# A change to a kernel

A Trainium2 kernel in Tile. Each change is traced through the code before it is run; then its result is given, and at the end why.

## The inputs

From the reference program:

~~~python
D_MODEL = 1024
BATCH = 1
SEQ = 512
DEPTH = 2
GRID_W = 64
CTX_LEN = 256
N_MIXERS = 3
EPS = 1e-6
N_HEADS = 16
N_KV_HEADS = 4
HEAD_DIM = D_MODEL // N_HEADS
Q_PER_KV = N_HEADS // N_KV_HEADS
QKV_DIM = (N_HEADS + 2 * N_KV_HEADS) * HEAD_DIM
ROPE_THETA = 10000.0
Q_BLOCK = 128
POOL_WINDOWS = (2, 4, 8, 16)
POOL_GROUP = D_MODEL // len(POOL_WINDOWS)
SSM_D_INNER = 2 * D_MODEL
SSM_HEAD_DIM = 64
SSM_HEADS = SSM_D_INNER // SSM_HEAD_DIM
SSM_GROUPS = 4
SSM_HPG = SSM_HEADS // SSM_GROUPS
SSM_STATE = 128
SSM_CONV = 4
SSM_CHUNK = 128
SSM_GN = SSM_GROUPS * SSM_STATE
SSM_CONV_DIM = SSM_D_INNER + 2 * SSM_GN
SSM_IN_DIM = SSM_D_INNER + SSM_CONV_DIM + 2 * SSM_HEADS
DT_MIN = 0.001
DT_MAX = 0.1
MOE_GROUPS = 4
MOE_EXPERTS_PER_GROUP = 8
MOE_EXPERTS = MOE_GROUPS * MOE_EXPERTS_PER_GROUP
MOE_TOPK = 2
MOE_HIDDEN = 512
MOE_BLOCK = 256
N_ATTN_LAYERS = (DEPTH + 2) // N_MIXERS
N_POOL_LAYERS = (DEPTH + 1) // N_MIXERS
N_SSM_LAYERS = DEPTH // N_MIXERS
~~~

The reference program's inputs, by name, type and shape:

~~~text
x: float32 [1, 512, 1024]
c: float32 [1, 1024]
ctx: float32 [1, 256, 1024]
c_ctx: float32 [1024]
w_ada: float32 [2, 1024, 6144]
b_ada: float32 [2, 6144]
norm_mix_g: float32 [2, 1024]
norm_ffn_g: float32 [2, 1024]
final_norm_g: float32 [1024]
attn_w_qkv: float32 [1, 1024, 1536]
attn_w_o: float32 [1, 1024, 1024]
attn_q_norm_g: float32 [1, 64]
attn_k_norm_g: float32 [1, 64]
pool_w: float32 [1, 4, 256, 256]
pool_scale: float32 [1, 1024]
ssm_w_in: float32 [0, 1024, 5184]
ssm_conv_w: float32 [0, 4, 3072]
ssm_conv_b: float32 [0, 3072]
ssm_dt_bias: float32 [0, 2, 32]
ssm_a_log: float32 [0, 2, 32]
ssm_d: float32 [0, 2, 32]
ssm_norm_g: float32 [0, 2048]
ssm_w_out: float32 [0, 2048, 1024]
moe_w_router_group: float32 [2, 1024, 4]
moe_w_router_expert: float32 [2, 1024, 32]
moe_w_gate_up: float32 [2, 32, 1024, 1024]
moe_w_down: float32 [2, 32, 512, 1024]
~~~

## The kernel

This version passes the check below. Parts that the changes do not touch are left out, as marked.

~~~python
from collections import deque
from contextlib import ExitStack
import numpy as np
import concourse.bass as bass
import concourse.tile as tile
from concourse import bacc, mybir
from concourse.bass import ds
from concourse.bass_utils import run_bass_kernel_spmd
F32 = mybir.dt.float32
F32R = mybir.dt.float32r
BF16 = mybir.dt.bfloat16
I32 = mybir.dt.int32
# ... lines 13 to 15 left out
PSUM = bass.MemoryType.PSUM
D = 1024
KD = D // 128
SEQ = 512
# ... lines 20 to 23 left out
HD = 64
# ... lines 25 to 28 left out
NE = 32
# ... lines 30 to 36 left out
EPS = 1e-6
BIG = 1e30
S8_SLOTS = 22
RING = 12
ADA_FIRST = 8
ADA_STEPS = (4, 4, 2, 2)
# ... lines 43 to 49 stand in the diff
for _n, _w in (("ident", 128), ("iota", SEQ), ("tcol", NT), ("w8", EPG), ("w4", NG),
               ("edge", 4 * 16), ("tri", 128), ("cos", NT * HD), ("sin", NT * HD)):
    _C[_n] = (_off, _off + _w)
    _off += _w
NCONST = _off
def make_consts():
    c = np.zeros((128, NCONST), np.float32)
# ... lines 57 to 80 left out
class Stream:
    def __init__(self, nc, pool):
        self.nc, self.pool = nc, pool
        self.todo, self.ready = deque(), deque()
        self.limit = 0
        self.out = 0
    def add(self, src, shape, key=None):
        self.todo.append((src, shape, key))
    def fill(self, limit=None):
        if limit is not None:
            self.limit = limit
        while self.todo and self.out < self.limit:
            src, shape, key = self.todo.popleft()
            t = self.pool.tile(shape, F32, tag="s8", name="wt")
            for z, part in enumerate(src if isinstance(src, list) else [src]):
                self.nc.sync.dma_start(t[:, z] if isinstance(src, list) else t, part)
            self.ready.append((key, t))
            self.out += 1
    def get(self, *key):
        while True:
# ... lines 101 to 104 left out
            self.fill(max(self.limit, self.out + 1))
    def done(self, n=1):
        self.out -= n
        self.fill()
def bcast_rows(ap, n):
    return bass.AP(tensor=ap.tensor, offset=ap.offset, ap=[[0, 128], [1, n]])
# ... lines 111 to 116 left out
class Banks:
    def __init__(self, pool, bufs, names=None):
        self.pool, self.bufs, self.names = pool, bufs, names or {}
    def tile(self, shape, dt, tag=None, name=None, bufs=None):
        tag = self.names.get(tag, tag)
        return self.pool.tile(shape, dt, tag=tag, name=name, bufs=self.bufs[tag])
class Fixed:
    def __init__(self, banks):
        self.tiles = {t: [banks.tile([128, 512], F32, tag=t, name="f" + t) for _ in range(n)] for t, n in banks.bufs.items()}
        self.n = dict.fromkeys(self.tiles, 0)
    def tile(self, shape, dt, tag=None, name=None, bufs=None):
        self.n[tag] += 1
        return self.tiles[tag][self.n[tag] % len(self.tiles[tag])]
class Kernel:
    def __init__(self, tc, a, out, stop=None):
        self.tc, self.nc, self.a, self.out, self.stop = tc, tc.nc, a, out, stop
    def build(self):
        tc, nc, a = self.tc, self.nc, self.a
        with ExitStack() as es:
            self.es = es
            pool = lambda s, name, bufs=1, **k: s.enter_context(tc.tile_pool(name=name, bufs=bufs, **k))
            self.pool = pool
            self.cp = pool(es, "const")
            self.dp = pool(es, "dram", space=bass.MemoryType.DRAM)
            self.sm = pool(es, "small", 2)
            self.s8 = pool(es, "s8", S8_SLOTS)
            es.enter_context(tc.manual_schedule())
            self.load_consts()
            self.plan_stream()
            with ExitStack() as sa:
                self.attention_layer(sa)
            with ExitStack() as sm:
                self.mp = pool(sm, "moe", 1)
# ... lines 150 to 159 stand in the diff
                if self.stop == "pool":
                    return self.dump_x()
                self.route()
                self.final(self.moe(1, self.prepare_final(), self.gained))
    def dump_x(self):
        for j in range(NT):
            self.nc.sync.dma_start(self.out[j * 128:(j + 1) * 128], self.x(j))
    def load_x(self):
        self.xt = [self.big([128, 2, D], F32, "x") for _ in range(2)]
        for j in range(NT):
            self.nc.sync.dma_start(self.x(j), self.a["x"][j * 128:(j + 1) * 128])
    def x(self, j):
        return self.xt[j // 2][:, j % 2]
    def load_consts(self):
# ... lines 174 to 180 left out
        self.xc = self.big([128, NC_, D], F32, "xc")
# ... lines 182 to 191 left out
        self.ones = cp.tile([128, 32], F32, name="ones")
        nc.vector.memset(self.ones, 1.0)
# ... lines 194 to 198 left out
    def gate_biases(self, i, queue):
        for h, m in enumerate((2, 5)):
            queue.dma_start(self.gates[64 * h:64 * h + 64].rearrange("(j c) n -> j c n", c=32)[:, 0],
                              self.a["b_ada"][i, m * D:(m + 1) * D].rearrange("(j n) -> j n", j=2))
# ... lines 203 to 205 left out
    def plan_stream(self):
        a = self.a
        st = self.st = Stream(self.nc, self.s8)
        def ada(i, b, ks=range(KD)):
            for k in ks:
                st.add(a["w_ada"][i][k * 128:(k + 1) * 128, b * 2048:(b + 1) * 2048], [128, 2048], ("ada", i, b, k))
        def qkv(n):
            for h in range(2):
                st.add(a["attn_w_qkv"][h * 512:(h + 1) * 512, n * 512:(n + 1) * 512].rearrange("(k p) n -> p k n", p=128),
# ... lines 215 to 222 left out
        def out(n, h):
            st.add(a["attn_w_o"][:, 4 * h:4 * h + 4, n * 512:(n + 1) * 512], [128, 4, 512], ("out", n, h))
# ... lines 225 to 232 left out
        def up(i, p):
            if p in ENDS:
                for k in range(KD):
                    st.add([rows2(a["moe_w_gate_up"][i, e], k // 2)[:, k % 2] for e in (2 * p, 2 * p + 1)], [128, 2, D])
                return
            for q in range(4):
                for e in (2 * p, 2 * p + 1):
                    st.add(rows2(a["moe_w_gate_up"][i, e], q), [128, 2, D])
        def down(i, p):
            if p == NPAIR - 1:
                for h in range(2):
                    for q in range(2):
                        st.add([rows2(a["moe_w_down"][i, e], q)[:, :, h * 512:(h + 1) * 512] for e in (2 * p, 2 * p + 1)],
                               [128, 2, 2, 512])
                return
            for q in range(2):
                for e in (2 * p, 2 * p + 1):
                    st.add(rows2(a["moe_w_down"][i, e], q), [128, 2, D])
# ... lines 251 to 270 left out
    def ada_part(self):
        nc = self.nc
        k, j = divmod(self.ada_k, 4)
        if j == 0:
            self.ada_w = self.st.get("ada", *self.ada_ib, k)
        nc.tensor.matmul(self.ada_ps[32 * j:32 * j + 32], self.cond[:, k], self.ada_w[:, j * 512:(j + 1) * 512],
                         start=(k == 0), stop=(k == KD - 1), tile_position=(0, 32 * j))
        if j == 3:
            self.st.done()
        self.ada_k += 1
        if self.ada_k == 4 * KD:
            self.ada_rows = self.sm.tile([128, 512], F32, name="ada_rows", bufs=1)
            nc.vector.tensor_copy(self.ada_rows, self.ada_ps)
    def ada_sums(self, i, b, other=()):
        nc = self.nc
        acc = self.big([128, 2048], F32, "acc")
        self.acc.append(acc)
        for k in range(KD):
            w = self.st.get("ada", i, b, k)
            for j in range(4):
                q = slice(j * 512, (j + 1) * 512)
                if k in other:
                    nc.scalar.activation(w[:, q] if k else acc[:, q], w[:, q], AF.Copy, scale=self.cond[:, k, 0:1])
                    if k:
                        nc.gpsimd.tensor_tensor(acc[:, q], acc[:, q], w[:, q], op=ALU.add)
                elif k == 0:
                    nc.vector.tensor_scalar(acc[:, q], w[:, q], self.cond[:, k, 0:1], None, op0=ALU.mult)
                else:
                    nc.vector.scalar_tensor_tensor(acc[:, q], w[:, q], self.cond[:, k, 0:1], acc[:, q], op0=ALU.mult, op1=ALU.add)
                if j == 3:
                    self.st.done()
                yield
    def ada_sums2(self, i, b):
        nc = self.nc
        acc = self.big([128, 2048], F32, "acc")
        self.acc.append(acc)
        for k in range(KD):
            w = self.st.get("ada", i, b, k)
            u, v = slice(0, ADA_CUT), slice(ADA_CUT, 2048)
            if k:
                nc.vector.scalar_tensor_tensor(acc[:, u], w[:, u], self.cond[:, k, 0:1], acc[:, u], op0=ALU.mult, op1=ALU.add)
                nc.scalar.activation(w[:, v], w[:, v], AF.Copy, scale=self.cond[:, k, 0:1])
                nc.gpsimd.tensor_tensor(acc[:, v], acc[:, v], w[:, v], op=ALU.add)
            else:
                nc.vector.tensor_scalar(acc[:, u], w[:, u], self.cond[:, k, 0:1], None, op0=ALU.mult)
                nc.scalar.activation(acc[:, v], w[:, v], AF.Copy, scale=self.cond[:, k, 0:1])
            self.st.done()
            yield
    def ada_total(self, i, b, no_dve=False):
        nc = self.nc
        p = self.bank("tr")
        acc = self.acc.popleft()
        for j in range(4):
            nc.tensor.matmul(p[32 * j:32 * j + 32], self.ones, acc[:, j * 512:(j + 1) * 512], start=True, stop=True,
                             tile_position=(0, 32 * j))
        rows = self.sm.tile([128, 512], F32, name="ada_rows", bufs=1)
        (nc.scalar.copy if no_dve else nc.vector.tensor_copy)(rows, p)
        return lambda: self.ada_place(i, b, rows, no_dve=no_dve)
    def ada_some(self, n):
        for _ in range(n):
# ... lines 331 to 370 left out
    def row_bcast(self, bank, m, g, eng=None):
        nc = self.nc
        for h in range(2):
            j = (0 if m == 2 else 2) + h
            p = bank("tr")
            nc.tensor.matmul(p, self.ident[:, 32 * j:32 * j + 1].to_broadcast([128, 128]), self.gates, start=True, stop=True)
            (nc.scalar.copy if eng is nc.scalar else nc.vector.tensor_copy)(g[:, h * 512:(h + 1) * 512], p)
    def rstd_steps(self, r, ss, first, name):
        nc, sm, n = self.nc, self.sm, r.shape[1]
# ... lines 380 to 389 left out
    def rstd_of(self, ss, n, d, name, fill=None):
        nc, sm = self.nc, self.sm
        v = sm.tile([128, n], F32, name=name + "v")
        nc.vector.tensor_scalar(v, ss, 1.0 / d, EPS, op0=ALU.mult, op1=ALU.add)
        r = sm.tile([128, n], F32, name=name + "r")
        nc.scalar.activation(r, v, AF.Sqrt)
        if fill:
            fill()
        nc.vector.reciprocal(r, r)
        t = sm.tile([128, n], F32, name=name + "t")
        nc.vector.tensor_mul(t, r, r)
        nc.vector.tensor_mul(t, t, v)
        nc.vector.tensor_scalar(t, t, -0.5, 1.5, op0=ALU.mult, op1=ALU.add)
        nc.vector.tensor_mul(r, r, t)
        return r
    def sumsq(self, xs, outs):
        nc = self.nc
        ss = self.sm.tile([128, len(xs)], F32, name="ss")
# ... lines 408 to 415 left out
        return self.s8.tile(shape, dt, tag="s8", name=name)
    def split(self, w, hi, lo, eng=None):
        self.nc.scalar.activation(hi, w, AF.Copy)
        (eng or self.nc.vector).tensor_tensor(lo, w, hi.bitcast(F32), op=ALU.subtract)
    def weight_parts(self, *key, engs=(None,)):
        whl, steps = {}, []
        def step(h, k):
            if k == 0:
                w = self.st.get(*key, h)
                for part in range(2):
                    whl[part, h] = self.big([128, 4, 512], F32R, "whl")
                whl[h] = w
            self.split(whl[h][:, k], whl[0, h][:, k], whl[1, h][:, k], engs[k % len(engs)])
            if k == 3:
                self.st.done()
        return whl, deque(lambda h=h, k=k: step(h, k) for h in range(2) for k in range(4))
# ... lines 432 to 451 left out
    def project(self, s1):
        nc, a, st, pool, sm, ps, ps3 = self.nc, self.a, self.st, self.pool, self.sm, self.ps, self.ps3
# ... lines 454 to 468 left out
        st.limit = 3
# ... lines 470 to 490 left out
        js = (4, 5)
        ss = sm.tile([128, 2], F32, name="ss2")
# ... lines 493 to 509 left out
        def h_make(cond, k):
            tg = f"q{k % 3 + 1}"
            h32 = tp.tile([128, 512], F32, tag=tg, bufs=2, name="h32")
            if cond == 0:
# ... lines 514 to 516 left out
                hi, lo = (hT[z, k // 4][:, k % 4] for z in range(2))
            else:
                hi, lo = (hT[z, 2][:, k:k + 2].rearrange("p k t -> p (k t)") for z in range(2))
# ... lines 520 to 527 left out
        for _ in range(4 * KD):
            self.ada_part()
        whl, work = self.weight_parts("qkv", 2, engs=(nc.vector, nc.gpsimd))
        js = range(NT)
        ss = sm.tile([128, NT], F32, name="ss4")
        for _ in range(4):
            work.popleft()()
        self.ada_end()
        for part in range(2):
# ... lines 537 to 548 left out
        def product(ch, j, whl, half=None):
            p = self.ps3.tile([128, 512], F32, tag="mm", name="pmm")
            if j < NT:
                self.matmul3(p, lambda z, k: hT[z, k // 4][:, k % 4, j * 128:(j + 1) * 128], whl, half=half)
            else:
                self.matmul3(p, lambda z, k: hT[z, 2][:, k, (j - NT) * 128:(j - NT + 1) * 128], whl, half=half)
            return p
        def turned(ch, j, p, meanwhile):
# ... lines 557 to 565 left out
            ss = sm.tile([128, nh], F32, name=f"ssh{nh}")
# ... lines 567 to 573 left out
            q2 = tp.tile([128, 8, HD], F32, name="q2", bufs=2)[:, :nh]
# ... lines 575 to 577 left out
            q3 = tp.tile([128, 8, HD], F32, name="q3", bufs=2)[:, :nh]
            nc.vector.tensor_tensor(q3, q1, tab[:, 0, j][:, None, :].to_broadcast([128, nh, HD]), op=ALU.mult)
            return ch, j, q3, q2
        def parted(ch, j, q3, q2, eng=nc.vector):
            if q2 is not None:
                q = q3 if eng is nc.vector else rest[:, 128:128 + 8 * HD].rearrange("p (h d) -> p h d", d=HD)
                eng.tensor_tensor(q, q3, q2, op=ALU.add)
                q3 = q
            hl = ap.tile([128, 8, 2, HD], F32R, name="hl")
            if eng is nc.gpsimd:
                eng.tensor_copy(hl[:, :, 0], q3)
                eng.tensor_tensor(hl[:, :, 1], q3, hl[:, :, 0].bitcast(F32), op=ALU.subtract)
            elif ch < 2:
                self.split(q3, hl[:, :, 0], hl[:, :, 1])
            else:
                self.split(q3[:, :, None, :].to_broadcast([128, NKV, 2, HD]), hl[:, :NKV], hl[:, NKV:])
            return ch, j, hl
        def place(ch, j, hl):
            tok = slice(j * 128, (j + 1) * 128)
            if self.kT is None:
                self.kT = [self.big([128, 2, NKEY], F32R, "kT") for _ in range(4)]
            if ch < 2 and j == 0:
                self.qT[ch] = [self.big([128, 4, SEQ], F32R, "qT") for _ in range(2)]
            for h4 in range(2):
                pt = self.ps3.tile([128, 512], F32R, tag="tr", name="pqt")
                for h in range(4):
                    nc.tensor.transpose(pt[:, h * 128:(h + 1) * 128], hl[:, 4 * h4 + h].rearrange("p a d -> p (a d)"), ident_r)
                if ch < 2:
                    later.append((self.qT[ch][h4][:, :, tok], pt.rearrange("p (h t) -> p h t", h=4)))
                else:
                    for kp in range(2):
                        later.append((self.kT[2 * kp + h4][:, :, tok],
                                      pt[:, kp * 256:(kp + 1) * 256].rearrange("p (h t) -> p h t", h=2)))
        later = []
        def placed():
            while later:
                nc.scalar.activation(*later.pop(0), AF.Copy)
# ... lines 615 to 628 left out
        def others(n, work):
            def meanwhile():
                if n - 2 in P2:
                    P3[n - 2] = parted(*P2.pop(n - 2))
                if work:
                    work.popleft()()
# ... lines 635 to 638 left out
            if work:
                work.popleft()()
            while P3:
                place(*P3.pop(min(P3)))
# ... lines 643 to 647 left out
        work = deque()
        for n, (ch, j) in enumerate(seq):
            if n in (0, 6, 10):
                while work:
                    work.popleft()()
                whl, (nxt, work) = whl if n == 0 else nxt, self.weight_parts("qkv", 0 if n == 0 else 1) if n < 10 else (None, deque())
            half = {1: lambda: chunks((3, 4, 5), range(3))}.get(n)
            P1[n] = ch, j, product(ch, j, whl, half)
# ... lines 656 to 660 left out
            others(n, work if n != 1 else None)
        N = len(seq)
# ... lines 663 to 665 left out
        hl = parted(*P2.pop(N - 1), nc.gpsimd)
        self.last = lambda: (place(*hl), placed())
        nc.scalar.activation(sm.tile([128, 1], F32, name="warm", bufs=1), self.ones[:, 0:1], AF.Exp)
        self.ada_some(ADA_FIRST)
    def attend(self):
        nc, st, sm, ps, ps3 = self.nc, self.st, self.sm, self.ps, self.ps3
# ... lines 672 to 674 left out
        def scores(n):
            kp, qt, gp, kvl = steps[n]
            P[n] = self.pp.tile([128, 2, NKEY], F32, name="P")
            for g in range(2):
                s = S[n, g] = ps3.tile([128, 1024], F32, tag="S", name="S")
                for n0, n1 in ((0, 512), (512, NKEY)):
                    for part in range(2):
                        nc.tensor.matmul(s[:, n0:n1], self.qT[kp][kvl][:, 2 * gp + g, qt * 128:(qt + 1) * 128],
                                         self.kT[2 * kp + part][:, kvl, n0:n1], start=(part == 0), stop=(part == 1))
                m = mx[n, g] = sm.tile([128, 1], F32, name="mx", bufs=4)
                nc.vector.tensor_reduce(m, s[:, :NKEY], axis=AX, op=ALU.max, negate=True)
        def expo(n):
            _, _, gp, kvl = steps[n]
            if n % 4 == 0:
                total[n // 4] = sm.tile([128, 4, 2], F32, name="total")
# ... lines 690 to 701 left out
        def values(n, cs):
            kp, qt, gp, _ = steps[n]
# ... lines 704 to 710 left out
            if gp == 1 and cs[-1] == NK - 1:
                over.append(n // 4)
        def divided(q):
            kp, qt = divmod(q, NT)
            hl = self.ohl[kp, qt // 2][:, :, :, qt % 2 * 128:(qt % 2 + 1) * 128]
            t = R.pop(q)
            nc.vector.tensor_tensor(t[:, 0], o.pop(q), t[:, 1], op=ALU.mult)
            self.split(t[:, 0].rearrange("p (g t) -> p g t", g=4), hl[:, 0], hl[:, 1], nc.gpsimd)
        def inverse(q):
            s = total.pop(q)
            nc.vector.reciprocal(s, s)
            t = self.ap.tile([128, 2, 512], F32, tag="hl", name="on") if q < 7 else self.pp.tile([128, 2, NKEY], F32, name="P")[:, :, :512]
# ... lines 723 to 726 left out
            r = ps.tile([128, 512], F32, tag=("ada", "o")[q % 2], name="r")
            for g in range(4):
                nc.tensor.transpose(r[:, g * 128:(g + 1) * 128], t[:, 0, g * 128:(g + 1) * 128], self.ident)
            nc.scalar.copy(t[:, 1], r)
        self.ssh = [sm.tile([128, NT], F32, name=f"ssx{h}", bufs=1) for h in range(2)]
        def half_square(j):
# ... lines 733 to 739 stand in the diff
                if n % 8 == 0:
                    self.ohl[n // 16, n // 8 % 2] = self.big([128, 2, 4, SEQ // 2], F32R, "ohl")
                scores(n)
            if n % 4 == 0 and 0 < n <= N:
                inverse(n // 4 - 1)
            if 0 < n <= N:
# ... lines 746 to 748 left out
            if n < N:
                expo(n)
                for _ in range(int(n not in ADA_REST) if n < 24 else 1 + n % 2):
                    next(sums[n // 12])
# ... lines 753 to 767 left out
            if n == N - 9:
                w1, work = self.weight_parts("out", 0, engs=(nc.gpsimd,))
            if N - 9 < n < N:
                st.limit = 2
                work.popleft()()
            if n in ADA_TOTALS:
                place = self.ada_total(*ADA_TOTALS[n])
# ... lines 775 to 782 stand in the diff
            if n == N - 3:
# ... lines 784 to 800 stand in the diff
        self.w2, self.sums = w2, sums[2]
    def norm_attended(self):
        nc, st, sm, mp, pm, w2 = self.nc, self.st, self.sm, self.mp, self.pm, self.w2
        self.norm_begin()
        self.route_begin()
        r, t = [], {}
        n = 0
        def turn(j, h):
            nonlocal n
            p = self.bank("tr")
            for k in range(4):
                nc.tensor.transpose(p[:, k * 128:(k + 1) * 128], self.x(j)[:, (4 * h + k) * 128:(4 * h + k + 1) * 128], self.ident)
            t[j, h] = mp.tile([128, 512], F32, tag="scat" if n % 3 else "aT", name="xT", bufs=2 if n % 3 else 1)
            n += 1
            nc.scalar.copy(t[j, h], p)
        def add(j, p):
            sl = slice(512, 1024)
            u = mp.tile([128, 512], F32, name="act")
            nc.vector.tensor_mul(u, p, self.gw[:, 0, sl])
# ... lines 820 to 839 stand in the diff
        def product(j, ks, p):
# ... lines 841 to 910 stand in the diff
        p = self.ps3.tile([128, 512], F32, tag="S", name="po")
        self.matmul3(p, lambda z, k: self.ohl[k // 4, j // 2][:, z, k % 4, j % 2 * 128:(j % 2 + 1) * 128], whl)
        return p
    def out_add(self, n, j, p):
        nc = self.nc
# ... lines 916 to 922 stand in the diff
        p = self.bank("tr")
        self.wr = lambda k: dst[:, k * (NG + NE):k * (NG + NE) + 128]
        for k in range(KD):
            nc.tensor.matmul(p[:, :128], B[:, k:k + 1].to_broadcast([128, 128]), self.wr(k), start=(k == 0), stop=(k == KD - 1))
        m = p[:, 128:128 + 2 * KD].rearrange("p (z q k) -> p z k q", z=2, k=2)
# ... lines 928 to 934 left out
        self.bw = self.sm.tile([128, NG + NE], F32, name="bw", bufs=1)
# ... lines 936 to 938 left out
    def norm_begin(self):
        self.parts = [[], []]
        self.L = self.sm.tile([128, NT, NG + NE], F32, name="L", bufs=1)
        self.lg = self.bank("lg")
    def norm_high(self, j, r):
        if j % 2 == 0:
            for z in range(2):
                self.parts[z].append(self.big([128, 2, D], F32R, "xnp"))
        hi, lo = (self.parts[z][j // 2][:, j % 2] for z in range(2))
        self.nc.scalar.activation(in_two(hi), by_two(self.x(j)), AF.Copy, scale=r)
        return hi, lo
    def norm_low(self, j, r, hi, lo, k):
        self.nc.vector.scalar_tensor_tensor(in_two(lo)[:, :, k], by_two(self.x(j))[:, :, k], r, in_two(hi.bitcast(F32))[:, :, k],
                                            op0=ALU.mult, op1=ALU.subtract)
    def split_norm(self, j, r, y=None):
        nc = self.nc
        hi, lo = self.norm_high(j, r)
        if y is None:
            for k in range(2):
                self.norm_low(j, r, hi, lo, k)
        else:
            nc.scalar.activation(in_two(y), by_two(self.x(j)), AF.Copy, scale=r)
            nc.gpsimd.tensor_tensor(lo, y, hi.bitcast(F32), op=ALU.subtract)
# ... lines 962 to 982 left out
    def choose(self, js):
        v = self.nc.vector
        n = js.stop - js.start
        b = lambda z, m: z.unsqueeze(len(z.shape)).to_broadcast(list(z.shape) + [m])
        L, og, both, le = self.L[:, js], self.og[:, js], self.both[:, js], self.le[:, js]
        def first(oh, src, best, order, m):
# ... lines 989 to 993 left out
            s = self.best[:, js]
# ... lines 995 to 997 left out
        v.tensor_reduce(self.m4[:, js], G, axis=AX, op=ALU.max)
        first(og, G, self.m4[:, js], self.w4, NG)
# ... lines 1000 to 1002 left out
        for c in range(2):
            top, oh8 = self.top[c][:, js], self.oh8[c][:, js]
            v.tensor_reduce(top, le, axis=AX, op=ALU.max)
            first(oh8, le, top, self.w8, EPG)
            if c == 0:
                v.scalar_tensor_tensor(le, oh8, -BIG, le, op0=ALU.mult, op1=ALU.add)
        two = self.two[:, js]
        v.tensor_add(two, self.oh8[0][:, js], self.oh8[1][:, js])
        self.spread(self.M, two, js)
    def spread(self, to, of, js):
        n = js.stop - js.start
        self.nc.vector.tensor_tensor(to[:, js].rearrange("p j (g e) -> p j g e", g=NG),
                                     of[:, :, None, :].to_broadcast([128, n, NG, EPG]),
                                     self.og[:, js].unsqueeze(3).to_broadcast([128, n, NG, EPG]), op=ALU.mult)
    def rank(self, js):
        nc, pr = self.nc, self.pr
        for j in js:
# ... lines 1020 to 1022 left out
        q = slice(js.start, js.stop)
        flat = lambda z: z.rearrange("p a b -> p (a b)")
        nc.vector.scalar_tensor_tensor(flat(self.rk[:, q]), pr[:, js.start * NE:js.stop * NE], 1.0, flat(self.M[:, q]), op0=ALU.add,
                                       op1=ALU.mult)
    def fullest_of(self):
        nc, pr = self.nc, self.pr
# ... lines 1029 to 1034 stand in the diff
        self.route_begin()
# ... lines 1036 to 1041 stand in the diff
        G, top = self.L[:, :, 0:NG], self.top
        pg = t([NT, NG], "pg")
        v.tensor_tensor(pg, G, self.m4[:, :, None].to_broadcast([128, NT, NG]), op=ALU.subtract)
        nc.scalar.activation(pg, pg, AF.Exp)
        gate = t([NT], "gate")
        v.tensor_reduce(gate, pg, axis=AX, op=ALU.add)
# ... lines 1048 to 1061 left out
    def slots(self):
# ... lines 1063 to 1066 left out
        yield
        pw = pm.tile([128, 512], F32, tag="c", name="pw")
        tmp = t([NT, NE], "tmp")
        for c in range(2):
# ... lines 1071 to 1073 left out
            ro = mp.tile([128, NT, 128], F32R, tag="scat", name="ro", bufs=2)
# ... lines 1075 to 1079 left out
            yield
# ... lines 1081 to 1083 left out
        sl = t([3, NE], "sl")
        v.tensor_copy(sl.rearrange("p a b -> p (a b)"), pw[:, :3 * NE])
        self.sinv, self.sw = t([NPAIR], "sinv"), t([NPAIR], "sw")
        for e in range(2):
            q = slice(64 * e, 64 * e + 64)
            v.tensor_copy(self.sinv[q], sl[q, 0, e::2])
            v.tensor_tensor(self.sw[q], sl[q, 1, e::2], sl[q, 2, e::2], op=ALU.add)
    def gather(self, i, k, OH, n, xe):
        nc, pm = self.nc, self.pm
        p = pm.tile([128, 512], F32, tag="t" if k % 2 else "ga", name="pga")
        z = 0
        for j in range(NT):
            for part in range(2):
                nc.tensor.matmul(p[:, :n], self.parts[part][j // 2][:, j % 2, k * 128:(k + 1) * 128], OH[:, j], start=(z == 0),
                                 stop=(z == 2 * NT - 1))
                z += 1
        self.modulated(i, k, p[:, :n], xe)
    def modulated(self, i, k, p, xe):
        nc = self.nc
        A, B = self.AB2[i][:, :KD], self.AB2[i][:, KD:]
        if k % 2:
            nc.vector.tensor_scalar(xe, p, A[:, k:k + 1], B[:, k:k + 1], op0=ALU.mult, op1=ALU.add)
        else:
            nc.scalar.activation(xe, p, AF.Identity, bias=B[:, k:k + 1], scale=A[:, k:k + 1])
    def up(self, xe, off, weights, after=lambda k: None):
# ... lines 1109 to 1111 left out
        for k in range(KD):
            w = weights(k)
            for h, p in enumerate((pg, pu)):
                for e in range(2):
                    nc.tensor.matmul(p[64 * e:64 * e + 64], xe(k)[:, off + 64 * e:off + 64 * e + 64],
# ... lines 1117 to 1130 left out
    def down(self, aT, weights, w, gf, after=lambda k: None):
        nc, mp, pm = self.nc, self.mp, self.pm
        py = [pm.tile([128, 512], F32, tag="y", name="py") for _ in range(2)]
# ... lines 1134 to 1140 left out
        y = self.big([128, 2, D], F32R, "y")
# ... lines 1142 to 1151 left out
    def scatter(self, inv):
        P = self.mp.tile([128, SEQ], F32R, name="scat", bufs=2)
        self.nc.vector.tensor_scalar(P, self.iota, inv, None, op0=ALU.is_equal)
        return P
    def combine(self, P, y, h, tags=("c",)):
        nc, pm = self.nc, self.pm
        def unit(j):
            p = pm.tile([128, 512], F32, tag=tags[j % len(tags)], name="pc")
            for part in range(2):
                nc.tensor.matmul(p, P[:, j * 128:(j + 1) * 128], y[:, part], start=(part == 0), stop=(part == 1))
# ... lines 1162 to 1164 left out
    def last_down(self, aT, w, gf, inv, after):
        nc, mp, pm, st = self.nc, self.mp, self.pm, self.st
        ss = [self.sm.tile([128, NT], F32, name=f"sq{h}") for h in range(2)]
        P = self.scatter(inv)
        py = [pm.tile([128, 512], F32, tag="y", name="py") for _ in range(2)]
        y = [self.big([128, 2, 512], F32R, "y") for _ in range(2)]
        def products(h, q):
            wd = st.get()
# ... lines 1173 to 1176 left out
            st.done()
# ... lines 1178 to 1180 left out
        def added(h, then=None):
            ps = [pm.tile([128, 512], F32, tag=t, name="pc") for t in ("c", "g", "c", "u")]
            for part in range(2):
                for j in range(NT):
                    nc.tensor.matmul(ps[j], P[:, j * 128:(j + 1) * 128], y[h][:, part], start=(part == 0), stop=(part == 1))
            for j in range(NT):
                xs = self.x(j)[:, h * 512:(h + 1) * 512]
                nc.vector.tensor_add(xs, xs, ps[j])
                nc.scalar.activation(mp.tile([128, 512], F32, name="act"), xs, AF.Square, accum_out=ss[h][:, j:j + 1])
                if then:
                    then(j)
# ... lines 1192 to 1199 left out
        nc.vector.tensor_scalar(ss[0], ss[0], 1.0 / D, EPS, op0=ALU.mult, op1=ALU.add)
        r = [self.sm.tile([128, 2], F32, name=f"nr{z}") for z in range(2)]
        steps = [self.rstd_steps(r[z], ss[1][:, 2 * z:2 * z + 2], ss[0][:, 2 * z:2 * z + 2], f"n{z}") for z in range(2)]
        def then(j):
            if j == 2:
                next(steps[0])
        added(1, then)
        def norms():
            next(steps[0])
            next(steps[1])
            for z in range(2):
                if z:
                    next(steps[1])
                for j in range(2):
                    yield 2 * z + j, r[z][:, j:j + 1]
        return norms()
    def overflow(self, i, gf):
        nc, tc, mp, a = self.nc, self.tc, self.mp, self.a
        rko = mp.tile([128, NT, NE], F32, name="r_tmp")
        banks, self.pm = self.pm, Fixed(self.pm)
        pm = self.pm
        wts = self.big([128, 2, D], F32, "wo")
        nc.vector.tensor_copy(rko, self.rk)
        n = nc.values_load(self.fullest[0:1, 0:1], min_val=0, max_val=SEQ, skip_runtime_bounds_check_because="a count of tokens")
        with tc.For_i(CAP, n, CAP):
            nc.vector.tensor_scalar(rko, rko, -float(CAP), None, op0=ALU.add)
            whl = self.shares()
            with tc.For_i(0, NPAIR, 1) as p:
# ... lines 1228 to 1237 left out
                OH = mp.tile([128, NT, 128], F32R, tag="scat", name="OHo", bufs=2)
                for j in range(NT):
                    nc.vector.tensor_tensor(OH[:, j].rearrange("p (e s) -> p e s", e=2),
# ... lines 1241 to 1243 left out
                for j in range(NT):
                    nc.tensor.matmul(pw[:, 0:8], OH[:, j], wp[:, j], start=(j == 0), stop=(j == NT - 1))
# ... lines 1246 to 1251 left out
                xe = self.fw[:, 1].rearrange("p (k n) -> p k n", k=KD)
                for k in range(KD):
                    self.gather(i, k, OH, 128, xe[:, k])
# ... lines 1255 to 1258 left out
                act = self.up(lambda k: xe[:, k], 0, lambda k: load("moe_w_gate_up", k))
# ... lines 1260 to 1264 left out
        self.pm = banks
    def one_hot_tile(self, OH, g, j):
        self.nc.vector.tensor_tensor(OH[:, j].rearrange("p (e s) -> p e s", e=4),
                                     self.iota[:, None, 0:CAP].to_broadcast([128, 4, CAP]),
                                     self.rk[:, j, 4 * g:4 * g + 4, None].to_broadcast([128, 4, CAP]), op=ALU.is_equal)
    def one_hot(self, g):
        OH = self.mp.tile([128, NT, 256], F32R, name="OH")
# ... lines 1272 to 1278 stand in the diff
        def gather(g, k):
            if k == 0:
                xe[g] = self.big([128, KD, 256], F32, "xe")
# ... lines 1282 to 1288 stand in the diff
                t = st.get()
                return t[:, 0], t[:, 1]
            if k % 2 == 0:
                hold[0] = [st.get(), st.get()]
            return hold[0][0][:, k % 2], hold[0][1][:, k % 2]
        def down_weights(k):
            if k % 2 == 0:
                hold[0] = [st.get(), st.get()]
            return hold[0][0][:, k % 2], hold[0][1][:, k % 2]
# ... lines 1298 to 1310 stand in the diff
                OH[g + 1] = self.one_hot(g + 1)
            act = self.up(lambda k: xe[g][:, k], p % 2 * 128, lambda k: up_weights(p, k), after=lambda k: used(p, k))
            for _ in early:
                pass
            turns = [lambda k=k: gather(g + 1, k) for k in range(p % 2 * 4, p % 2 * 4 + 4)] if g + 1 < NPAIR // 2 else []
            for n in range(3):
# ... lines 1317 to 1326 left out
            if p in (NPAIR - 3, NPAIR - 2):
                next(late, None)
            w, inv = self.sw[:, p:p + 1], self.sinv[:, p:p + 1]
            if p == NPAIR - 1:
                nc.scalar.activation(self.sm.tile([128, 1], F32, name="warm", bufs=1), self.rk[:, 0, 0:1], AF.Sqrt)
                return self.last_down(aT, w, gf, inv, then)
            y = self.down(aT, down_weights, w, gf, lambda k: k % 2 and st.done(2))
            P = self.scatter(inv)
            comb = [unit for h in range(2) for unit in self.combine(P, y[h], h)]
    def prepare_pool(self):
        nc, a = self.nc, self.a
        gw = self.gw = self.big([128, 2, D], F32, "gw")
        pw = self.pw = self.big([128, 8, 256], F32, "pw")
        nc.sync.dma_start(gw[:, 1, :NWR], a["w_router"][1])
        self.row_load("pool_scale", lambda h: gw[32 * h:32 * h + 1, 0, :512])
        nc.sync.dma_start(pw, a["pool_w"].rearrange("g (k p) n -> p (g k) n", p=128))
        yield
        for h in range(2):
            row = self.gates[32 * h:32 * h + 1]
            nc.gpsimd.tensor_tensor(row, row, gw[32 * h:32 * h + 1, 0, :512], op=ALU.mult)
        self.row_bcast(self.bank, 2, gw[:, 0])
        for g in range(4):
            nc.gpsimd.tensor_tensor(pw[:, 2 * g:2 * g + 2], pw[:, 2 * g:2 * g + 2],
                                    gw[:, 0, None, g * 256:(g + 1) * 256].to_broadcast([128, 2, 256]), op=ALU.mult)
    def scaled(self, norms, outs):
        nc = self.nc
        engs = nc.vector, None, nc.vector, nc.gpsimd
        for j, r in norms:
            if engs[j] is None:
                nc.scalar.activation(outs[j], self.x(j), AF.Copy, scale=r)
            else:
                engs[j].tensor_scalar(outs[j], self.x(j), r, 0.0, op0=ALU.mult, op1=ALU.add)
    def pool_layer(self, norms):
        nc, mp, pm, st, sm, pw = self.nc, self.mp, self.pm, self.st, self.sm, self.pw
        xn = [self.big([128, 2, D], F32, "xn") for _ in range(2)]
        xnj = [xn[j // 2][:, j % 2] for j in range(NT)]
        self.ada_begin(pm, 1, 2, "ga")
        def ada(n):
            for _ in range(4 * n):
                self.ada_part()
        ada(1)
        self.scaled(norms, xnj)
        PAD = 16
# ... lines 1370 to 1381 left out
        def sums(k, ab, eng):
# ... lines 1383 to 1385 left out
            w, lo, hi = 2, 1, SEQ + 2 * PAD
            while w < WINDOWS[g]:
                o = w // 2
                eng.tensor_tensor(other[:, lo + o:hi - o], c[:, lo:hi - 2 * o], c[:, lo + 2 * o:hi], op=ALU.add)
                c, other, w, lo, hi = other, c, 2 * w, lo + o, hi - o
# ... lines 1391 to 1398 left out
        def project(g):
            ps = []
            for jj in range(2):
# ... lines 1402 to 1406 left out
                ps.append(p)
            return g, ps
        ss = sm.tile([128, NT, 4], F32, name="ss16")
        def added(g, ps):
            q = slice(g * 256, (g + 1) * 256)
            for jj in range(2):
                xs = self.xt[jj][:, :, q]
                nc.vector.tensor_add(xs, xs, ps[jj])
                for j in (2 * jj, 2 * jj + 1):
                    junk = mp.tile([128, 256], F32, name="act")
                    nc.scalar.activation(junk, self.x(j)[:, q], AF.Square, accum_out=ss[:, j, g:g + 1])
        xT = []
        def turn(k, tag, eng):
            if not xT:
                xT.extend(self.big([128, 4, 512], F32, "xT") for _ in range(2))
# ... lines 1422 to 1424 left out
            (nc.scalar.copy if eng is nc.scalar else nc.vector.tensor_copy)(xT[k // 4][:, k % 4], p)
# ... lines 1426 to 1434 left out
        sums(7, ab[7], nc.gpsimd)
        sums(5, ab[5], nc.gpsimd)
        for k in (0, 1):
            sums(k, ab[k], nc.vector)
# ... lines 1439 to 1443 left out
        sums(3, ab[3], nc.gpsimd)
        sums(6, ab[6], nc.vector)
# ... lines 1446 to 1451 left out
        sums(4, ab[4], nc.vector)
# ... lines 1453 to 1456 left out
        sums(2, ab[2], nc.vector)
# ... lines 1458 to 1466 left out
        self.router(1, self.gw[:, 1])
# ... lines 1468 to 1475 left out
        nc.vector.tensor_reduce(st4, ss, axis=AX, op=ALU.add)
# ... lines 1477 to 1491 left out
        self.fw = self.gw
# ... lines 1493 to 1542 left out
~~~

## The check

Each version is built for the chip and then run in the instruction-level simulator with its race detector on. The run must end, and the outputs must be finite and agree with the reference within bounds. A version can fail by a data race, a semaphore race, a deadlock, NaN or inf, wrong values, a read of memory that it has not written, or a refusal by the build. The simulator fills memory that was never written with NaN and refuses most reads of bytes that still belong to an earlier tile. Tile gives a tile its slot at its first write; tiles of one tag take their slots in the order in which the code first writes them, while other ready work may be reordered; a deadlock over slots is found when the kernel is built.

## Change 1, to the kernel above

~~~diff
--- before.py
+++ after.py
@@ -43,7 +43,7 @@
 ADA_REST = (0, 1, 4, 8, 12, 16, 19, 23)
 ADA_TOTALS = {12: (0, 2), 24: (1, 0)}
 ADA_CUT = 1024
-ADA_LAST = (0, 4, 8, 8)
+ADA_LAST = (2, 1, 5, 6, 6, 0, 0)
 ENDS = 0, NPAIR - 1
 _C = {}
 _off = 0
@@ -150,10 +150,10 @@
                 self.pm = Banks(pool(sm, "psmoe", 1, space=PSUM),
                                 {"g": 1, "u": 1, "t": 1, "y": 2, "ga": 1, "c": 2}, {"tr": "y", "lg": "ga"})
                 self.bank = lambda tag: self.pm.tile([128, 512], F32, tag=tag, name="pb")
-                xe = self.norm_attended()
+                xe, later = self.norm_attended()
                 if self.stop == "attn":
                     return self.dump_x()
-                norms = self.moe(0, self.prepare_pool(), first=xe)
+                norms = self.moe(0, self.prepare_pool(), first=xe, later=later)
                 if self.stop == "moe0":
                     return self.dump_x()
                 self.pool_layer(norms)
@@ -733,7 +733,7 @@
             o = self.ap.tile([128, 2, 512], F32, tag="hl", name="ot")
             nc.scalar.activation(o[:, 0], self.x(j)[:, :512], AF.Square, accum_out=self.ssh[0][:, j:j + 1])
         N = len(steps)
-        sums = self.ada_sums2(0, 2), self.ada_sums2(1, 0), self.ada_sums(1, 1, (1, 7))
+        sums = self.ada_sums2(0, 2), self.ada_sums2(1, 0), self.ada_sums(1, 1, (1,))
         out = {}
         for n in range(N + 3):
             if n < N:
@@ -775,8 +775,8 @@
             if n - 1 in ADA_TOTALS:
                 place()
             if n == N - 6:
-                self.row = self.dp.tile([2, 512], F32, name="row")
-                for h in range(2):
+                self.row = self.dp.tile([4, 512], F32, name="row")
+                for h in range(4):
                     nc.sync.dma_start(self.row[h:h + 1], self.gates[32 * h:32 * h + 1])
             if n == N - 4:
                 self.prepare_out()
@@ -784,17 +784,18 @@
                 self.prepare_route()
             if n == N - 1:
                 self.load_x()
-                w2, work = self.weight_parts("out", 1, engs=(nc.gpsimd,))
+                w2, work = self.weight_parts("out", 1)
             if n >= N - 1:
                 out[n - N + 1] = self.out_product(n - N + 1, w1)
             if n >= N:
                 self.out_add(0, n - N, out.pop(n - N))
                 half_square(n - N)
-                for _ in range(3):
+                for _ in range(4):
                     if work:
                         work.popleft()()
                 for _ in range(ADA_LAST[n - N]):
                     next(sums[2])
+        nc.scalar.activation(sm.tile([128, 1], F32, name="warm", bufs=1), self.ones[:, 0:1], AF.Sqrt)
         st.fill(8)
         self.out_add(0, 3, out.pop(3))
         half_square(3)
@@ -820,20 +821,21 @@
             nc.vector.tensor_tensor(self.x(j)[:, sl], self.x(j)[:, sl], u, op=ALU.add)
             u = mp.tile([128, 512], F32, name="act")
             nc.scalar.activation(u, self.x(j)[:, sl], AF.Square, accum_out=self.ssh[1][:, j:j + 1])
-        def norm(j):
+        def norm(j, fill=None):
             ss = sm.tile([128, 1], F32, name="ss1")
             nc.vector.tensor_add(ss, self.ssh[0][:, j:j + 1], self.ssh[1][:, j:j + 1])
-            r.append(self.rstd_of(ss, 1, D, f"n1{j}"))
+            r.append(self.rstd_of(ss, 1, D, f"n1{j}", fill))
         OH = mp.tile([128, NT, 256], F32R, name="OH")
-        banks = {}
+        banks, hl = {}, {}
+        low = lambda j, k: self.norm_low(j, r[j], *hl[j], k)
         def zeros(k, tag):
             banks[k] = pm.tile([128, 512], F32, tag=tag, name="pga")
             nc.tensor.matmul(banks[k], self.tri_b[:, 0:1].to_broadcast([128, 128]), self.ones_b[:, 0:1].to_broadcast([128, 512]),
                              start=True, stop=False)
-        def gather(k, js):
+        def gather(k, js, parts=range(2)):
             for z in range(2):
                 for j in js:
-                    for part in range(2):
+                    for part in parts:
                         nc.tensor.matmul(banks[k][:, z * 256:(z + 1) * 256],
                                          self.parts[part][j // 2][:, j % 2, (k + z) * 128:(k + z + 1) * 128], OH[:, j], start=False,
                                          stop=(z == 1 and j == NT - 1 and part == 1))
@@ -841,70 +843,80 @@
             self.matmul3(p, lambda z, k: self.ohl[k // 4, j // 2][:, z, k % 4, j % 2 * 128:(j % 2 + 1) * 128], w2, ks)
         for j in range(NT):
             p = pm.tile([128, 512], F32, tag="gu"[j % 2], name="po")
-            product(j, range(KD // 2), p)
+            cut = 4 if j == 1 else 3
+            product(j, range(cut), p)
             if j:
                 turn(j - 1, 1)
                 for h in range(2):
                     self.logits(j - 1, h, t.pop((j - 1, h)))
             turn(j, 0)
             if j:
+                hl[j - 1] = self.norm_high(j - 1, r[j - 1])
                 self.add_shift(j - 1, r[j - 1])
-                hl = self.norm_high(j - 1, r[j - 1])
             if j > 1:
                 self.choose(slice(0, 2) if j == 2 else slice(2, 3))
-            product(j, range(KD // 2, KD), p)
+            product(j, range(cut, KD), p)
             add(j, p)
             if j == 1:
                 st.fill(10)
             if j < NT - 1:
-                norm(j)
+                norm(j, (lambda: low(j - 1, 0)) if j else None)
                 if j:
-                    for k in range(2):
-                        self.norm_low(j - 1, r[j - 1], *hl, k)
-            if j == 0:
-                for _ in range(ADA_LAST[3]):
-                    next(self.sums)
+                    low(j - 1, 1)
+            for _ in range(ADA_LAST[3 + j]):
+                next(self.sums)
         st.fill(12)
+        self.fw = self.gw
+        self.row_spread(1, self.fw[:, 0])
         self.rank(range(3))
         self.logits(3, 0, t.pop((3, 0)))
+        zeros(4, "c")
+        zeros(6, "c")
         turn(3, 1)
-        norm(3)
-        for z in range(3):
+        for z in range(2):
             self.one_hot_tile(OH, 0, z)
-        for k in range(2):
-            self.norm_low(2, r[2], *hl, k)
-        zeros(4, "c")
-        gather(4, range(3))
+        norm(3, lambda: low(2, 0))
+        gather(4, range(2))
         self.logits(3, 1, t.pop((3, 1)))
+        hl[3] = self.norm_high(3, r[3])
+        low(2, 1)
+        self.one_hot_tile(OH, 0, 2)
         self.add_shift(3, r[3])
-        hi, lo = self.norm_high(3, r[3])
         self.choose(slice(3, 4))
-        zeros(6, "c")
         zeros(0, "g")
         zeros(2, "u")
         for k in (6, 0, 2):
-            gather(k, range(3))
-        self.fw = self.gw
-        self.row_bcast(self.bank, 5, self.fw[:, 0], nc.scalar)
-        self.norm_low(3, r[3], hi, lo, 0)
+            gather(k, range(2))
+        for k in (4, 6, 0, 2):
+            gather(k, range(2, 3))
+        low(3, 0)
         self.rank(range(3, 4))
         self.one_hot_tile(OH, 0, 3)
-        self.norm_low(3, r[3], hi, lo, 1)
         self.fullest_of()
+        low(3, 1)
+        self.spread_two()
         xe = self.big([128, KD, 256], F32, "xe")
         for k in range(0, KD, 2):
-            gather(k, range(3, 4))
+            gather(k, range(3, 4), (0,))
+        for k in range(0, KD, 2):
+            gather(k, range(3, 4), (1,))
             for z in range(2):
                 self.modulated(0, k + z, banks[k][:, z * 256:(z + 1) * 256], xe[:, k + z])
-        self.gate_biases(1, nc.scalar)
-        self.ada_total(1, 1, True)()
-        return xe
+        def later():
+            self.gate_biases(1, nc.scalar)
+            place = self.ada_total(1, 1, True)
+            yield
+            place()
+            yield
+        return xe, later()
     def bank(self, tag):
         return self.ps3.tile([128, 512], F32, tag=tag, name="pb")
     def prepare_out(self):
         self.gw = self.big([128, 2, D], F32, "gw")
-        self.nc.sync.dma_start(self.gw[:, 0], bass.AP(tensor=self.row.tensor, offset=self.row.offset, ap=[[0, 128], [1, D]]))
+        self.row_spread(0, self.gw[:, 0])
         self.nc.sync.dma_start(self.gw[:, 1, :NWR], self.a["w_router"][0])
+    def row_spread(self, n, to):
+        self.nc.sync.dma_start(to, bass.AP(tensor=self.row.tensor, offset=self.row.offset + n * D, ap=[[0, 128], [1, D]]))
     def prepare_route(self):
         self.router(0, self.gw[:, 1])
     def out_product(self, j, whl):
@@ -916,7 +928,7 @@
         sl = slice(n * 512, (n + 1) * 512)
         t = self.ap.tile([128, 2, 512], F32, tag="hl", name="ot")[:, 0]
         nc.vector.tensor_mul(t, p, self.gw[:, 0, sl])
-        nc.gpsimd.tensor_tensor(self.x(j)[:, sl], self.x(j)[:, sl], t, op=ALU.add)
+        nc.vector.tensor_tensor(self.x(j)[:, sl], self.x(j)[:, sl], t, op=ALU.add)
     def router(self, i, dst):
         nc = self.nc
         A, B = self.AB[i, 4, 0], self.AB[i, 3, 0]
@@ -1029,6 +1041,7 @@
         for z in range(NT):
             nc.tensor.matmul(pr[:, NT * NE:(NT + 1) * NE], self.ones_b, self.M[:, z], start=(z == 0), stop=(z == NT - 1))
         nc.vector.tensor_reduce(self.fullest, pr[:, NT * NE:(NT + 1) * NE], axis=AX, op=ALU.max)
+    def spread_two(self):
         for c in range(2):
             self.spread(self.oh[c], self.oh8[c], slice(0, NT))
     def route(self):
@@ -1036,6 +1049,7 @@
         self.choose(slice(0, NT))
         self.rank(range(NT))
         self.fullest_of()
+        self.spread_two()
     def shares(self):
         nc, mp, v = self.nc, self.mp, self.nc.vector
         t = lambda shape, name, dt=F32: mp.tile([128] + shape, dt, name="r_" + name)
@@ -1272,7 +1286,7 @@
         for j in range(NT):
             self.one_hot_tile(OH, g, j)
         return OH
-    def moe(self, i, late, then=lambda: None, first=None):
+    def moe(self, i, late, then=lambda: None, first=None, later=iter(())):
         nc, st = self.nc, self.st
         gf = self.fw[:, 0]
         xe, OH = ({0: first}, {}) if first is not None else ({}, {0: self.one_hot(0)})
@@ -1282,7 +1296,7 @@
             self.gather(i, k, OH[g], 256, xe[g][:, k])
         self.overflow(i, gf)
         early = self.slots()
-        st.fill(RING + 2)
+        st.fill(RING + 2 - (first is not None))
         hold, comb = {}, []
         def up_weights(p, k):
             if p in ENDS:
@@ -1298,13 +1312,15 @@
         def used(p, k):
             if p == 0:
                 next(early, None)
+                if k in (4, 6):
+                    next(later, None)
             if p in ENDS:
                 st.done()
             elif k % 2:
                 st.done(2)
         for k in range(KD if first is None else 0):
             gather(0, k)
-        st.limit -= 2
+        st.limit = RING
         for p in range(NPAIR):
             g = p // 2
             if p % 2 == 0 and p + 2 < NPAIR:
~~~

### Trace

1. The hunks in order.
- `ADA_LAST` becomes seven counts for `sums[2]`.
- `build` unpacks `xe, later` and hands `later` to `moe`.
- `ada_sums(1, 1, (1,))`: k = 7 moves from ScalarE/GpSimd to VectorE.
- `self.row` grows to `[4, 512]` in DRAM, filled from `gates` partitions 0, 32, 64, 96.
- `weight_parts("out", 1)` splits on VectorE; four work steps per trip; a warm `Sqrt`.
- `norm` gains `fill`; `hl` becomes a dict; `low`; `gather` gains `parts`.
- Loop over j: `cut` 3 or 4, `norm_high` before `add_shift`, sums steps each trip.
- Tail: `row_spread(1, ...)` replaces `row_bcast`; `zeros(4/6, "c")` move up; gathers split; `spread_two`; `later` generator.
- `out_add`: the add moves to VectorE.
- `fullest_of` split; `route` calls `spread_two`.
- `moe`: stream limit 13 when `first` is given, then `RING`; `later` stepped at k = 4, 6 of pair 0.

2. Generator count. `ada_sums` yields 8 × 4 = 32 times. From the printed lines, `sums[n // 12]` for n ≥ 24 gives `1 + n % 2`. With 8 quarters (`q < 7`) of 4 steps N = 32, so n = 24..31 gives 12. Old: 0 + 4 + 8 + 8 = 20, total 32. New: `attend` takes 2 + 1 + 5 = 8, `norm_attended` takes `ADA_LAST[3..6]` = 6 + 6 + 0 + 0 = 12, total 32. The 32nd `next` runs the last `st.done()` before its yield, so the accumulator is complete at j = 1.

3. Work queue. Eight steps; n = 32 and 33 pop four each, n = 34 finds it empty behind `if work`. At h = 1, k = 0 two more `whl` tiles come from "s8" one trip earlier than before, after `st.done()` of h = 0 has freed a slot. `split` with `engs=(None,)` resolves to `self.nc.vector`, with SBUF operands in partition 0.

4. Does `self.row[2:4]` hold the m = 5 gate when it is written? `row_bcast` shows m = 5 in `gates` partitions 64 and 96 (`j = 2 + h`). `ADA_TOTALS = {12: (0, 2), ...}`: block b = 2 is columns 4096..6143, so m = 4 and 5; `place()` runs at n = 13. The DMA reads at n = N − 6 = 26, after it. The body of `ada_place` is left out. The old `row_bcast` read these partitions later, and the only placement between, `(1, 0)` at n = 25, covers m = 0 and 1 and also precedes n = 26. The rows are final by then.

5. `row_spread(1, ...)` reads offset `1 * D` = 1024 for 1024 elements of a 2048-element tile: elements 1024..2047, rows 2 and 3, in bounds. The source repeats with step 0; the Trainium skill, "DMA: Bandwidth & Descriptors", allows a repeating source and says a dependent DMA must wait on the first one's completion. The AP is built from `self.row.tensor`, so Tile holds the tile's identity for that wait, as it does for `row_spread(0, ...)`. The destination `gw[:, 0]` was last read by `add(3, p)`, which precedes it in the code, so the write waits for that read. `gf` is read first in `overflow`, later.

6. PSUM tag "c", two slots. `zeros(4, "c")` and `zeros(6, "c")` now precede `turn(3, 1)`. `turn` uses `bank("tr")`, mapped to "y"; `lg` maps to "ga"; products use "g" and "u". Can `pr` sit on "c"? The old code also held banks 4 and 6 live together before `rank(range(3, 4))` and `fullest_of`, which read `pr`, so with two slots `pr` cannot be on "c". `logits(3, 1)` now falls between; its body is left out. `zeros(0, "g")` and `zeros(2, "u")` follow the `add` of j = 2 and 3, which free those slots.

7. Accumulation. Each bank gets one `start=True` over all 512 columns, then only `start=False`. Bank 4: j = 0, 1; then j = 2; then j = 3 part 0; then j = 3 part 1. Banks 6, 0, 2: j = 0, 1; j = 2; j = 3 both parts. Every (z, j, part) occurs once; `stop` falls on the last. No other `start=True` touches these banks while they are live.

8. Inputs of the gathers. `low(0, ·)` runs at j = 1, `low(1, ·)` at j = 2, inside and after `norm`; `r[j - 1]` and `hl[j - 1]` exist by then. `gather(4, range(2))` needs `OH[:, 0:2]`, written just before, after `rank(range(3))`. `low(2, 0)`, `low(2, 1)` and `one_hot_tile(OH, 0, 2)` precede `gather(k, range(2, 3))`. `low(3, 1)` precedes the part 1 gathers. The r tiles have distinct names `n1{j}r`, so none is recycled. In `rstd_of`, `fill` sits between the `Sqrt` and the reciprocal and touches neither `v` nor the new `r`.

9. `product` splits as 0..2 plus 3..7, or 0..3 plus 4..7; every k is covered once. How `matmul3` sets `start` is left out; its `ks` argument is a range in both forms.

10. `later`. At p = 0, k = 4: `gate_biases(1)` overwrites `gates`, `ada_total` takes a "y" slot. At that point in pair 0 `down` has not yet allocated `py`, so "y" is free. `early` uses "c". `rows` is copied at once, freeing the bank; `place()` runs at k = 6. `gates` has no reader of layer 0 left, since `row` was copied at n = 26. `prepare_pool` reads the layer 1 gate at p = NPAIR − 2, after placement. Does `ada_place(1, 1)` overwrite something layer 0 still needs? The old code ran it before `moe(0)` entirely, so layer 0's `gather` and `modulated(0, ...)` never depended on its absence. In `moe(1)` the default `iter(())` yields nothing.

11. Slots of "s8", 22 in all. The `acc` tile now lives until k = 4 of pair 0, one extra slot; the fill drops from 14 to 13 to match. The old `limit -= 2` gave 12, and `st.limit = RING` gives 12 in both layers. Outstanding tiles fall from 13 as `done` is called. `overflow`'s `wo` tile and its loop come with `acc` still live; stream count there is 12, as before, plus one. Earlier, `st.fill(10)` at j = 1 precedes the last six sums steps, so the k = 6 and 7 weights are still out and count toward the 10. The full tally of live tiles rests on left-out lines; the margin at `overflow` cannot be summed. Visible there: 12 stream, x 2, parts 4, gw, xe, acc, wo = 22, which fits exactly.

12. `spread_two` runs after `fullest_of` in both callers and before `shares` and `slots`. The warm `Sqrt` reads the memset `ones`. `out_add` on VectorE reads SBUF x and t, both from partition 0.

13. No fault is found in the printed lines. The riskiest points are the slot count at `overflow`, 22 of 22 on the visible tiles, closed afterward by `RING + 2 - (first is not None)`, and the DRAM read in `row_spread(1, ...)`, fed by the `range(4)` copy at n = 26. A deadlock over slots is the first alternative. The forecast is a pass.

Verdict before the run: it passes the check (chance of passing: 77 in 100).

### Result

The version deadlocked.

~~~text
DeadlockException: Deadlock detected!
Tile wo_3720 (needed by I-3729, BassTileLoopBlock from kernel.py::1238) is waiting for a slot of tag 's8' of pool 's8' (bufs=22); only 21 of that tag's slots are held (by acc_2566, gw_2809, wt_3198, wt_3201, wt_3204, wt_3207, wt_3210, wt_3300, wt_3361, wt_3364, wt_3383, wt_3389, wt_3552, wt_3554, x_2988, x_2989, xe_3686, xnp_3340, xnp_3341, xnp_3511, xnp_3512), but this control-flow block can't start until as many are free as its body uses.
If the tiles on a line above must be live at the same time, raise bufs= for their tag or give some of them another tag.
  line 1556, in kernel: nc = program(a)
[cut]
~~~

## Trying a fix

The message names `wo_3720`, needed by the loop block I-3729. It lists 21 of 22 "s8" slots: `acc`, `gw`, twelve `wt`, two `x`, `xe`, four `xnp`. One is free, enough for `wo` alone, so the block must use more; likely the second is a `y` of `down`, called in left-out lines. Step 11 reached 22 with `wo` and reserved nothing else. The change moves `self.ada_total(1, 1, True)` into `later`, first stepped at k = 4 of pair 0, after `overflow`. So `acc_2566` stays live at the loop, while `st.fill(12)` still permits twelve weights; `RING + 2 - (first is not None)` drops one only after `overflow`. A repair can free one slot before the loop. Lowering `st.fill(12)` to 11 keeps `later` deferred; calling it before `moe` would undo that.

~~~diff
--- before.py
+++ after.py
@@ -866,5 +866,5 @@
             for _ in range(ADA_LAST[3 + j]):
                 next(self.sums)
-        st.fill(12)
+        st.fill(11)
         self.fw = self.gw
         self.row_spread(1, self.fw[:, 0])
~~~

The last `wt` of the list is no longer fetched before the loop, so 20 slots are held and two are free. That matches the passing version: twelve weights without `acc`. After the loop, 13 weights and nine other tiles make 22, and each `done` then brings the stream to 12. `acc` ends at k = 4, before `xe` of the next group and `y` need slots. The remaining risk is a fault in the deferred placement or the gathers that this build error hid. Chance of passing: 82 in 100.

The patched version passed the check.

The pass confirms that one weight fewer at the loop's entry lets the block start; the patched version was not run on a chip. That the second tile is `y` stays a guess at left-out lines. The patch cures the fault for the check, keeps all of `later`, and gives up one prefetched weight before `overflow`. "would undo that" goes too far for `ada_total`: it returns a lambda, so `place()` could still be deferred.

## Why change 1 failed

The deciding rule comes from the message: a control-flow block cannot start until as many slots are free as its body uses for the tiles first written in it. Before the change, `self.ada_total(1, 1, True)()` ran at the end of `norm_attended`, so the last readers of `acc` stood before `overflow` and did not wait for its loop. That order left room for the body's tiles.

On a chip. The build stops while the instructions are being ordered, so no program exists and nothing reaches a chip.

The trace in hindsight. Step 11 reached the place and closed it wrongly with "which fits exactly". Its held tiles match the message, but it assumed that the loop takes only `wo` from "s8". It also said the margin "cannot be summed" and then summed it.

The printed code gave cause for doubt: `overflow` calls `self.gather` and `self.up` in the loop, so an expert's down product likely follows, and `down` allocates `y` through `self.big`.

Step 13 called the count "closed afterward by `RING + 2 - (first is not None)`". That `st.fill` stands after `self.overflow(i, gf)` and cannot free a slot for it. The patched version lowers the limit in `norm_attended`, where it takes effect in time. Step 13 did name a deadlock over slots as the first alternative.

Step 3 was also false, without bearing on the result: the step h = 1, k = 0 is the fifth of eight, so it falls in the second trip (n = N + 1) with three steps per trip and with four, not "one trip earlier than before".

To carry over. When the last reader of a pooled tile is deferred past a control-flow block such as a `For_i` loop, count the tag's slots held at the block's entry and add the slots of that tag that the body uses for the tiles first written in it, helpers included. A lower prefetch limit counts only if it takes effect before the block.
